# A change to a kernel

A Trainium2 kernel in raw Bass. Each change is traced through the code before it is run; then its result is given, and at the end why.

## The inputs

From the reference program:

~~~python
D_MODEL = 1024
BATCH = 1
SEQ = 512
DEPTH = 2
GRID_W = 64
CTX_LEN = 256
EPS = 1e-6
F32 = jnp.float32
A_HEADS = 4
A_HEAD_DIM = 64
A_WIDTH = A_HEADS * A_HEAD_DIM
A_CHUNK = 128
B_HEADS = 8
B_NOPE = 64
B_ROPE = 32
B_QK = B_NOPE + B_ROPE
B_V = 64
B_WIDTH = B_HEADS * B_V
B_Q_RANK = 256
B_KV_RANK = 128
B_QBLOCK = 128
ROPE_THETA = 10000.0
C_HEADS = 4
C_DK = 64
C_DV = 64
C_KWIDTH = C_HEADS * C_DK
C_WIDTH = C_HEADS * C_DV
C_CHUNK = 64
D_MIX = A_WIDTH + B_WIDTH + C_WIDTH
IN_SPLITS = (A_WIDTH, A_WIDTH, B_Q_RANK, B_KV_RANK, B_ROPE, C_KWIDTH, C_KWIDTH, C_KWIDTH, C_WIDTH, C_WIDTH)
D_IN = sum(IN_SPLITS)
SPLIT_IDX = tuple(sum(IN_SPLITS[:i + 1]) for i in range(len(IN_SPLITS) - 1))
P_HEADS = 8
P_KEY_DIM = 256
P_N_KEYS = 128
P_N_EXPERTS = P_N_KEYS * P_N_KEYS
P_TOPK = 16
P_TOKEN_BLOCK = 128
kernel_name = 'hybrid_dit_gmlp_mla_hgrn2_peer'
_drawn_inputs = setup_inputs
def setup_inputs(seed: int = 0) -> dict:
    key = jax.random.key(seed)
    ks = jax.random.split(key, 26)
    def nrm(k, shape, scale=1.0):
        return jax.random.normal(k, shape, dtype=F32) * scale
    def gain(k, shape):
        return 1.0 + 0.02 * jax.random.normal(k, shape, dtype=F32)
    return {
        'x': nrm(ks[0], (BATCH, SEQ, D_MODEL)),
        'c': nrm(ks[1], (BATCH, D_MODEL)),
        'ctx': nrm(ks[2], (BATCH, CTX_LEN, D_MODEL)),
        'c_ctx': nrm(ks[3], (D_MODEL,)),
        'ln1_w': gain(ks[4], (DEPTH, D_MODEL)),
        'ln2_w': gain(ks[5], (DEPTH, D_MODEL)),
        'w_mod': nrm(ks[6], (DEPTH, D_MODEL, 6 * D_MODEL), 0.5 * D_MODEL ** -0.5),
        'b_mod': nrm(ks[7], (DEPTH, 6 * D_MODEL), 0.02),
        'w_in': nrm(ks[8], (DEPTH, D_MODEL, D_IN), D_MODEL ** -0.5),
        'w_out': nrm(ks[9], (DEPTH, D_MIX, D_MODEL), D_MIX ** -0.5),
        'a_norm_w': gain(ks[10], (DEPTH, A_WIDTH)),
        'a_w_s': nrm(ks[11], (DEPTH, A_HEADS, A_CHUNK, A_CHUNK), A_CHUNK ** -0.5),
        'a_b_s': gain(ks[12], (DEPTH, A_HEADS, A_CHUNK)),
        'b_q_norm_w': gain(ks[13], (DEPTH, B_Q_RANK)),
        'b_w_uq': nrm(ks[14], (DEPTH, B_Q_RANK, B_HEADS * B_QK), B_Q_RANK ** -0.5),
        'b_kv_norm_w': gain(ks[15], (DEPTH, B_KV_RANK)),
        'b_w_ukv': nrm(ks[16], (DEPTH, B_KV_RANK, B_HEADS * (B_NOPE + B_V)), B_KV_RANK ** -0.5),
        'b_q_head_norm_w': gain(ks[17], (DEPTH, B_QK)),
        'b_k_head_norm_w': gain(ks[18], (DEPTH, B_QK)),
        'c_lb_logits': nrm(ks[19], (DEPTH, 2, C_KWIDTH)),
        'c_out_norm_w': gain(ks[20], (DEPTH, C_DV)),
        'p_w_q': nrm(ks[21], (DEPTH, D_MODEL, P_HEADS * P_KEY_DIM), D_MODEL ** -0.5),
        'p_sub_keys': nrm(ks[22], (DEPTH, P_HEADS, 2, P_N_KEYS, P_KEY_DIM // 2), (P_KEY_DIM // 2) ** -0.5),
        'p_u': nrm(ks[23], (DEPTH, P_N_EXPERTS, D_MODEL), D_MODEL ** -0.5),
        'p_v': nrm(ks[24], (DEPTH, P_N_EXPERTS, D_MODEL), 1.0),
    }
def setup_inputs(seed=0):
    import zlib
    import numpy as np
    out = dict(_drawn_inputs(seed))
    spreads = {}
    factors = {'a_norm_w': 2.968,
     'a_b_s': 3.076,
     'b_q_norm_w': 7.634,
     'b_kv_norm_w': 4.848,
     'b_q_head_norm_w': 7.867,
     'b_k_head_norm_w': 6.51,
     'c_out_norm_w': 3.658}
    for name, (base, spread) in spreads.items():
        noise = np.random.default_rng([zlib.crc32(name.encode()), seed]).standard_normal(out[name].shape)
        drawn = base * np.exp(spread * noise) if base else spread * noise
        out[name] = __import__('jax').numpy.asarray(drawn.astype(out[name].dtype))
    for name, factor in factors.items():
        out[name] = (out[name] * factor).astype(out[name].dtype)
    return out
~~~

## The kernel

This version passes the check below. Parts that the changes do not touch are left out, as marked.

~~~python
from collections import defaultdict
from contextlib import ExitStack
import numpy as np
import concourse.bass as bass
from concourse import mybir
P = 128
DEPTH = 2
D = 1024
KD = D // P
NCTX, NLAT = 256, 512
T = NCTX + NLAT
NTT = T // P
# ... lines 13 to 19 left out
AX = mybir.AxisListType
LAT, CTX = (NCTX, NLAT, 0), (0, NCTX, 1)
BH, BN, BR, BV = 8, 64, 32, 64
BQK = BN + BR
PH, NK, TOPK = 8, 128, 16
LEVELS = (64, 32, 16, 8, 4, 2, 1)
NLB = 7
TB = 32
NTB = T // TB
MOD_TILES = 6 * KD
MOD_FIRST = 2 * KD
MOD_LATER = DEPTH * MOD_TILES - MOD_FIRST
MOD_OWN, MOD_NEXT = (32, 16), (24, 8)
OWN0 = (MOD_FIRST, MOD_FIRST + MOD_OWN[0] + MOD_NEXT[0])
NEXT0 = tuple(n + m for n, m in zip(OWN0, MOD_OWN))
assert NEXT0[-1] + MOD_NEXT[-1] == DEPTH * MOD_TILES
# ... lines 36 to 41 left out
N_TILES = DEPTH * LAYER_TILES
# ... lines 43 to 58 left out
GATHERED = (((0, P), (P, P), (NCTX, HALF)), ((NCTX, P), (NCTX + P, HALF)))
# ... lines 60 to 82 left out
    def upto(self, sem, k=1):
        self.n[sem] += k
        return self.at(sem, self.n[sem])
# ... lines 86 to 95 left out
def build_program(nc, mod_pairs, mod_tiles, tiles, x_in, consts, params, bmod, cond, cond_rows, arow, aws, bw, keys, lblog, rope, expert_pairs, rows0, rows1, gates, out):
    sem_ctx = ExitStack()
    def semaphore(name):
        return sem_ctx.enter_context(nc.semaphore(name))
# ... lines 100 to 122 left out
    psum_V_full = semaphore("psum_V_full")
    psum_V_free = semaphore("psum_V_free")
# ... lines 125 to 130 left out
    dve_chain = semaphore("dve_chain")
# ... lines 132 to 153 left out
    khat_ready = semaphore("khat_ready")
    gx_exp = semaphore("gx_exp")
    khT_ready = semaphore("khT_ready")
    states_zero = semaphore("states_zero")
# ... lines 158 to 166 stand in the diff
    o_root = semaphore("o_root")
    units_done = semaphore("units_done")
    o_normed = semaphore("o_normed")
    bw_landed = semaphore("bw_landed")
# ... lines 171 to 207 left out
    def place(name, shape, dt=F32, offset=None):
        size = int(np.prod(shape[1:])) * 4
        if offset is None:
            offset = at[0]
            at[0] += (size + 31) // 32 * 32
        return nc.alloc_sbuf_tensor_at(name, shape, dt, offset=offset)
    xT = place("xT", [P, KD, T])
    raw = place("raw", [P, RAW, D])
    SH = at[0]
    split_hi = place("split_hi", [P, SPLIT, KD, P], F32R)
    split_lo = place("split_lo", [P, SPLIT, KD, P], F32R)
    HB = at[0]
    h_hi = place("h_hi", [P, KD, T], F32R)
    h_lo = place("h_lo", [P, KD, T], F32R)
    CW = consts.shape[1]
    cst = place("cst", [P, CW])
    mod = place("mod", [P, DEPTH * MOD_TILES, 2])
    modA = place("modA", [P, DEPTH, 2, KD, 2])
    par = place("par", [P, DEPTH, NPAR])
    bm = place("bm", [P, DEPTH * MOD_TILES])
    lb = place("lb", [P, 8, 4])
    c_raw = place("c_raw", [P, KD, 2])
    small = place("small", [P, 160])
    first_key = place("first_key", [P, 4, 2])
    ident2 = place("ident2", [P, HALF])
    RB = at[0]
    assert RB + 75520 <= nc.sbuf_usable_end, (RB + 75520, nc.sbuf_usable_end)
    def in_r(name, offset, shape, dt=F32):
        assert offset + int(np.prod(shape[1:])) * 4 <= nc.sbuf_usable_end - RB, name
        return place(name, shape, dt, RB + offset)
    o = [0]
    def const(w):
        o[0] += w
        return cst[:, o[0] - w:o[0]]
    ident, ones, bones, iota = const(P), const(P), const(P), const(P)
    iota16 = const(TOPK)
    masks = const(NLB * 64).rearrange("p (l t) -> p l t", l=NLB)
    resets = const(T + 1)
    assert o[0] == CW
    a_wsT = in_r("a_wsT", 71424, [P, 4, P])
    a_bias = in_r("a_bias", 73472, [P, 2, P])
    a_norm = in_r("a_norm", 74496, [P, 256])
    mod_w = [place("mod_w%d" % m, [P, 2, KD, P], F32, SH + 8192 * m) if m < 2 else
             in_r("mod_w%d" % m, 15360 + 8192 * (m - 2), [P, 2, KD, P]) for m in range(MOD_SLOTS)]
# ... lines 252 to 258 left out
    ci = in_r("ci", 27648, [P, NTT, 256])
    cq = in_r("cq", 33792, [P, 2, T])
    lf = in_r("lf", 39936, [P, 4, T])
    kk = in_r("kk", 52224, [P, 4, T])
    cb_f = in_r("cb_f", 0, [P, 2, T])
# ... lines 264 to 275 stand in the diff
    lvls = (place("lvl0", [P, 2, NLB, P], F32, SH), place("lvl1", [P, 2, NLB, P], F32, SH + 8192),
            place("lvl2", [P, 2, NLB, P], F32, HL + 12288))
    def halves(ap, offset, m, step):
        return bass.AP(ap.tensor, ap.offset + offset, [list(ap.ap[0]), [2 * m, P // (2 * m)], [step, 2], [1, m]])
    o_sq = in_r("o_sq", 24576, [P, T])
    o_rt = in_r("o_rt", 70656, [P, T])
    w_uq = place("w_uq", [P, 2048 + 1024], F32, SH + 18432)
    bc = in_r("bc", 27648, [P, 4, T])
    pt = in_r("pt", 39936, [P, PT_SLOTS, 2, NLAT])
    vt = place("vt", [P, NTT, BH // 2, 3 * BV], F32, SH)
    qn = in_r("qn", 52224, [P, 2, T])
    kn = in_r("kn", 58368, [P, 2, T])
    q_sq = place("q_sq", [P, T], F32, HL + 18432)
    k_sq = place("k_sq", [P, T], F32, HL + 21504)
    q_raw = place("q_raw", [P, T], F32, HL)
    q_rot = place("q_rot", [P, T], F32, HL + 3072)
    k_raw = place("k_raw", [P, T], F32, HL + 6144)
    h_rt = place("h_rt", [P, 2, T], F32, HL + 9216)
    sums = in_r("sums", 64512, [P, 2, T])
    cond_r = place("cond_r", [P, 2, D], F32, SH + 18432)
    mod_prod = place("mod_prod", [P, D], F32, SH + 18432 + 8192)
    cond_late = in_r("cond_late", 0, [P, 2, D])
    prod_late = in_r("prod_late", 8192, [P, D])
    mod_sum = place("mod_sum", [P, MOD_OWN[0], 2], F32, SH + 18432 + 12288)
# ... lines 300 to 335 left out
    W_hi, W_lo, gel, g_in, rows = [], [], [], [], []
# ... lines 337 to 344 left out
    psV = nc.alloc_psum_tensor("psV", [P, 4, 512], F32)
    psA = nc.alloc_psum_tensor("psA", [P, 4, 512], F32)
    def resident(q):
        return psV[:, q] if q < 4 else psA[:, q - 3]
    def y_bank(j, c):
        return psV[:, 0] if j == 2 else psA[:, 2 * j + c]
    IN0 = [l * LAYER_TILES for l in range(DEPTH)]
# ... lines 352 to 358 left out
    def recurrence_units(l):
        return [(hp, s, tt, tt == (s + n) // P - 1) for hp in range(2) for s, n, _ in segs_of(l, False)
                for tt in range(s // P, (s + n) // P)]
# ... lines 362 to 365 left out
        l, t = divmod(n, LAYER_TILES)
        assert t < PLAIN_TILES
        return l * PLAIN_TILES + t
    block = sem_ctx.enter_context(nc.Block())
# ... lines 370 to 375 stand in the diff
        tile_n = [0]
        passed = [0]
        fresh = [None]
        def mm(out_, lhsT, rhs, start, stop, last=False):
            ins = nc.tensor.matmul(out_, lhsT, rhs, start=start, stop=stop)
            if passed[0] and not last:
                ins.then_inc(tile_passed, passed[0])
                passed[0] = 0
            return ins
# ... lines 385 to 390 left out
        def three(out_, a_hi, a_lo, b_hi, b_lo, start, stop):
            mm(out_, a_hi, b_hi, start, False)
            mm(out_, a_hi, b_lo, False, False)
            return mm(out_, a_lo, b_hi, False, stop, last=stop)
        def feature_tile(ring, segs, banks=2):
            w = next_tile()
            ps, full, free = (psA, psum_A_full, psum_A_free) if ring == "A" else (psV, psum_V_full, psum_V_free)
# ... lines 398 to 422 left out
        def sum_rows(segs, matrix, src, steps=1, rows=P):
            f = seen.bank(psum_A_free)
            pe.wait_ge(psum_A_free, seen.upto(psum_A_free, 2))
            for b, (s, n, _) in enumerate(segs):
                for k in range(steps):
                    ins = mm(psA[0:rows, f + b, 0:n], matrix, src(k)[:, s:s + n], k == 0, k == steps - 1,
                             last=k == steps - 1)
            ins.then_inc(psum_A_full, 2)
        def modulation():
            f = seen.bank(psum_V_free)
            pe.wait_ge(psum_V_free, seen.upto(psum_V_free, 4))
# ... lines 434 to 439 left out
            ins.then_inc(psum_V_full, 4)
# ... lines 441 to 469 left out
                    feature_tile("V", own)
                    held[l].append(seen.n[psum_V_free])
                elif p not in (5, 9):
                    feature_tile("A", both if p < 4 or p in (10, 13) else own)
# ... lines 474 to 476 left out
        def gated_mlp(l):
# ... lines 478 to 480 left out
            for hp in range(2):
                f = seen.bank(psum_V_free)
                pe.wait_ge(psum_V_free, seen.upto(psum_V_free, 2))
# ... lines 484 to 490 left out
                ins.then_inc(psum_V_full, 2)
        def hgrn(l):
# ... lines 493 to 504 left out
            for i in range(NTT - 1):
                f = seen.bank(psum_V_free)
                pe.wait_ge(psum_V_free, seen.upto(psum_V_free, 2))
                for d in range(2):
                    c = (chunk_f, chunk_b)[d][i]
                    for t in range(2):
                        dt = 2 * d + t
                        ins = mm(psV[:, f, dt * P:(dt + 1) * P], khT[:, c, dt], ci[:, c, t * P:(t + 1) * P],
                                 True, True, last=dt == 3)
                ins.then_inc(psum_V_full, 2)
            pe.wait_ge(qexp_ready, seen.upto(qexp_ready))
            pe.wait_ge(state_ready, seen.upto(state_ready))
            def scores(u):
                hp, _, tt, _ = units[u]
                lvl = lvls[u % 3]
# ... lines 520 to 536 stand in the diff
                t = tt - s // P
                own_tokens = slice(tt * P, (tt + 1) * P)
                o_ = psA[:, fo, t * P:(t + 1) * P]
                ins = mm(o_, states[:, hp, tt], lf[:, hp, own_tokens], True, False, last=True)
# ... lines 541 to 555 stand in the diff
                    out_full[l].append(seen.n[psum_A_free])
                    pe.sem_inc(att_used, 1)
                else:
                    ins.then_inc(att_used, 1)
            units = recurrence_units(l)
            scores(0)
            pe.wait_ge(psum_V_full, seen.n[psum_V_free])
            pe.sem_inc(unit_passed, 1)
            for u, (_, s, tt, _) in enumerate(units):
                if u + 1 < len(units):
                    scores(u + 1)
                if tt == s // P:
                    fo = seen.bank(psum_A_free)
                    out_bank[l].append(fo)
                    pe.wait_ge(psum_A_free, seen.upto(psum_A_free, 2))
                output(u, fo)
        def attention(l):
# ... lines 573 to 576 left out
            def project_q(h):
                f = seen.bank(psum_A_free)
                pe.wait_ge(psum_A_free, seen.upto(psum_A_free, 2))
                for b, (s, n, _) in enumerate(own):
# ... lines 581 to 613 left out
            def turned_scores(h, s, n, j):
                f = seen.bank(psum_A_free)
                pe.wait_ge(psum_A_free, seen.upto(psum_A_free, 2))
                for b in range(2):
                    c = (2 * j + b) * P
                    ins = mm(psA[:, f + b, 0:n], kn[0:BQK + 1, h % 2, c:c + P], qn[0:BQK + 1, h % 2, s:s + n], True, True,
                             last=True)
# ... lines 621 to 633 left out
            pe.wait_ge(psum_V_free, seen.n[psum_V_free] + 4)
# ... lines 635 to 644 left out
            for h in range(-1, BH):
# ... lines 646 to 684 left out
                last = (0, NCTX, 0) if context else (s1, n1, 2)
# ... lines 686 to 697 left out
                feature_tile("V", segs)
# ... lines 699 to 702 left out
        def route(l):
            segs = segs_of(l, False)
            pe.wait_ge(keys_landed, seen.upto(keys_landed, 16))
            def score(t):
                pe.wait_ge(q_ready, seen.upto(q_ready))
                f = seen.bank(psum_V_free)
                pe.wait_ge(psum_V_free, seen.upto(psum_V_free, 2))
# ... lines 710 to 713 left out
                ins.then_inc(psum_V_full, 2)
            for t in range(WQ_TILES):
                feature_tile("A", segs)
# ... lines 717 to 729 left out
            pe.wait_ge(psum_V_free, seen.upto(psum_V_free, 2))
# ... lines 731 to 748 left out
            pe.sem_inc(psum_V_full, 2)
            for n in range(EX0[l], EX0[l] + EXPERT_TILES, 2):
                seen.n[raw_landed[n % RAW]] += 16
        def build_gates(l):
            tb0, tb1 = gate_blocks(l)
            assert not passed[0]
            with pe.Fori(0, (tb1 - tb0) // 2) as i:
                seen.enter(i, {oh_ready: 2 * GROUPS, oh_first: 2 * GROUPS, oh_last: GROUPS, psum_A_free: 2 * GROUPS})
                for g in range(2 * GROUPS):
# ... lines 758 to 763 left out
                    for j in range(4):
                        ins = mm(psA[:, f, j * P:(j + 1) * P], onehot[:, g % 4, 1, j], onehot[:, g % 4, 0, j], True, True,
                                 last=True)
# ... lines 767 to 770 left out
        def experts(l):
# ... lines 772 to 782 left out
            def apply_v(w, c, part, first=False, end=False):
                for i in part:
                    k, a, b, q, c0 = pieces[i]
# ... lines 786 to 823 left out
            pe.wait_ge(psum_V_free, seen.n[psum_V_free] + 4)
# ... lines 825 to 838 left out
            for j, (_, count) in enumerate(GATHERED[l]):
                for k in range(KD):
                    y_ = y_token(j)[:, k]
                    c0 = k * count
# ... lines 843 to 852 left out
        pe.sem_inc(psum_V_free, 4)
# ... lines 854 to 865 left out
        pe.wait_ge(psum_V_full, seen.n[psum_V_free])
    @block.sync
    def _(sp):
        seen = Counts()
# ... lines 870 to 939 left out
    def _(pool):
        seen = Counts()
# ... lines 942 to 950 left out
        a_weights(0)
        for b in range(2):
            seen.n[g_stored[b]] = 16
        for l in range(DEPTH):
# ... lines 955 to 960 stand in the diff
                pool.dma_start(cond_late[:], cond_rows).then_inc(cond_landed, 16)
            pool.wait_ge(mix_ready, seen.upto(mix_ready, KD))
            pool.dma_start(keysT[:], keys[l]).then_inc(keys_landed, 16)
            tb0, tb1 = gate_blocks(l)
# ... lines 965 to 968 left out
            def first_one_hots(i, last):
                for g in range(2 * GROUPS):
                    pool.wait_ge(oh_passed, seen.at(oh_passed, base + g - 2 + (2 * GROUPS * steps if last else 0)))
                    pool.wait_ge(pool_chain, seen.upto(pool_chain))
                    if not last:
# ... lines 974 to 1003 left out
            last = len(GATHERED[l]) - 1
# ... lines 1005 to 1020 left out
    def _(act):
        seen = Counts()
        seen.n[psum_A_free] = 4
        A = nc.scalar.activation
        splits = [0]
        def split_to(end):
            while splits[0] < end:
# ... lines 1028 to 1033 left out
                A(split_hi[:, n % SPLIT].rearrange("p k n -> p (k n)"), raw[:, n % RAW, :], ACT.Copy).then_inc(hi_done, 1)
# ... lines 1035 to 1065 left out
        def copy_pair(f, segs, fn, dst, rows=slice(0, P), src_rows=None, **kw):
# ... lines 1067 to 1070 left out
        def token_values(dst, segs):
            for s, n, _ in segs:
                f = seen.bank(psum_A_full)
                act.wait_ge(psum_A_full, seen.upto(psum_A_full, 2))
                A(dst[:, s // P:(s + n) // P, :].rearrange("p t c -> p (t c)"), pair(f)[:, 0:2 * n], ACT.Copy).then_inc(psum_A_free, 2)
                act.wait_ge(psum_A_free, seen.upto(psum_A_free, 2))
        def in_projection(l):
# ... lines 1078 to 1130 left out
            for t in range(2):
                copy_pair(banks[t], own, ACT.Copy, au[:, t]).then_inc(psum_A_free, 2)
                act.wait_ge(psum_A_free, seen.upto(psum_A_free, 2))
            for t in range(2):
                f, full = held[l][2 * t:2 * t + 2]
                act.wait_ge(psum_V_full, full)
                for b, (s, n, _) in enumerate(own):
                    ins = A(cg[:, t, s:s + n], psV[:, f + b, 0:n], ACT.Silu)
                ins.then_inc(psum_V_free, 2)
                act.wait_ge(psum_V_free, full + 4)
# ... lines 1141 to 1161 left out
        def hgrn(l):
            for tt in range(NTT):
                f = seen.bank(psum_A_full)
                act.wait_ge(psum_A_full, seen.upto(psum_A_full, 2))
                A(khT[:, tt].rearrange("p d n -> p (d n)"), psA[:, f, :], ACT.Copy).then_inc(psum_A_free, 2)
                act.wait_ge(psum_A_free, seen.upto(psum_A_free, 2))
            act.sem_inc(khT_ready, 1)
            for d, part in enumerate((cb_f, cb_b)):
                ins = A(lf[:, 2 * d:2 * d + 2], part[:], ACT.Exp)
            ins.then_inc(gx_exp, 1)
            act.wait_ge(gx_exp, seen.upto(gx_exp))
# ... lines 1173 to 1186 stand in the diff
        def attention(l):
            own, both = segs_of(l, False), segs_of(l, True)
            t0 = own[-1][0]
            act.wait_ge(units_done, seen.upto(units_done))
            A(k_sq[64:96, :], krx[64:96, 0, :], ACT.Square).then_inc(kr_squared, 1)
            act.wait_ge(kr_squared, seen.upto(kr_squared))
            def project_q(h):
# ... lines 1194 to 1197 left out
                for b, (s, n, _) in enumerate(own):
                    A(q_raw[0:BQK, s:s + n], psA[0:BQK, f + b, 0:n], ACT.Copy)
                    A(q_sq[0:BQK, s:s + n], psA[0:BQK, f + b, 0:n], ACT.Square)
                    ins = A(q_rot[64:96, s:s + n], psA[96:128, f + b, 0:n], ACT.Copy)
                ins.then_inc(psum_A_free, 2)
                act.wait_ge(psum_A_free, seen.upto(psum_A_free, 2))
            def project_k(h):
                f = seen.bank(psum_A_full)
                act.wait_ge(psum_A_full, seen.upto(psum_A_full, 2))
                for b, (s, n, _) in enumerate(both):
                    A(k_raw[0:BN, s:s + n], psA[0:BN, f + b, 0:n], ACT.Copy)
# ... lines 1209 to 1212 left out
            def roots(hp=None):
# ... lines 1214 to 1225 left out
                if hp is not None:
                    f = seen.bank(psum_A_full)
                    act.wait_ge(psum_A_full, seen.upto(psum_A_full, 2))
                    if l or hp:
                        act.wait_ge(o_normed, 2 * l + hp)
# ... lines 1231 to 1317 left out
        def mix_high(chunks):
            for k in chunks:
                act.wait_ge(mix_lo, seen.upto(mix_lo))
                A(h_hi[:, k, T0[0]:T], mixF[:, k, T0[0]:T], ACT.Copy).then_inc(mix_ready, 1)
                act.wait_ge(mix_ready, seen.upto(mix_ready))
        def route(l):
            segs = segs_of(l, False)
            for t in range(WQ_TILES):
# ... lines 1326 to 1328 left out
                copy_pair(f, segs, ACT.Copy, q_hp[:, t % 2]).then_inc(psum_A_free, 2)
                act.wait_ge(psum_A_free, seen.upto(psum_A_free, 2))
                act.sem_inc(q_ready, 1)
            for j in range(len(GATHERED[l])):
                f = seen.bank(psum_A_full)
                act.wait_ge(psum_A_full, seen.upto(psum_A_full, 2))
                A(h_token(j), as_h(psA[:, f:f + 2, :].rearrange("p b n -> p (b n)"), j), ACT.Copy).then_inc(psum_A_free, 2)
                act.wait_ge(psum_A_free, seen.upto(psum_A_free, 2))
            act.sem_inc(htok_ready, 1)
            for tt in route_order(l):
# ... lines 1339 to 1345 left out
                A(idxT[:, :, tt * P:(tt + 1) * P],
                                psA[:, f, 0:384].rearrange("p (j t) -> p j t", j=3), ACT.Copy).then_inc(psum_A_free, 1)
# ... lines 1348 to 1352 left out
        def build_gates(l):
# ... lines 1354 to 1362 left out
            def move_gates(i, count):
                for b in range(2):
                    act.wait_ge(g_stored[b], seen.at(g_stored[b], seen.n[g_stored[b]]))
                    seen.n[g_stored[b]] += 16
                    for g in range(b * GROUPS, (b + 1) * GROUPS):
# ... lines 1368 to 1373 left out
                        A(g_buf[:, b, :, 4 * (g - b * GROUPS):4 * (g - b * GROUPS) + 4],
                          psA[:, f, :].rearrange("p (t i) -> p i t", t=4), ACT.Copy).then_inc(psum_A_free, 1)
# ... lines 1376 to 1379 left out
            A(minus_gate[:, start:tb1 * TB], idxT[:, 2, start:tb1 * TB], ACT.Copy, scale=-1.0).then_inc(act_chain, 1)
# ... lines 1381 to 1389 left out
        def experts(l):
# ... lines 1391 to 1396 left out
            def high(c, s):
# ... lines 1398 to 1400 left out
                A(W_hi[l][:, c], gel[l][:, c], ACT.Copy).then_inc(whi_ready, 1)
            unit = [0]
            def weigh(count):
                for _ in range(count):
# ... lines 1405 to 1412 left out
                    A(w, w, ACT.Copy, scale=pick_g[:, u:u + 1]).then_inc(pick_gated, 1)
# ... lines 1414 to 1470 left out
    def _(dve):
        seen = Counts()
        seen.n[psum_V_free] = 4
        V = nc.vector
        splits = [0]
        def split_one():
# ... lines 1477 to 1483 left out
            V.tensor_tensor(split_lo[:, n % SPLIT].rearrange("p k n -> p (k n)"), raw[:, n % RAW, :],
                            split_hi[:, n % SPLIT].rearrange("p k n -> p (k n)").bitcast(F32), ALU.subtract).then_inc(lo_done, 1)
# ... lines 1486 to 1539 left out
        def value_squares(l):
            t0 = segs_of(l, False)[-1][0] // P
            dve.wait_ge(av_squared, seen.upto(av_squared))
            V.tensor_reduce(small[:, 4 * t0:24], av_sq[:, t0:].rearrange("p t (h c) -> p (t h) c", c=64), AX.X, ALU.add).then_inc(a_sums, 1)
            dve.wait_ge(a_sums, seen.upto(a_sums))
        def value_norm(l):
# ... lines 1546 to 1548 left out
            V.tensor_tensor(v4, v4, small[:, 24 + 4 * t0:48].unsqueeze(2).broadcast_to([P, 24 - 4 * t0, 64]), ALU.mult).then_inc(dve_chain, 1)
            dve.wait_ge(dve_chain, seen.upto(dve_chain))
            dve.wait_ge(aw_landed, seen.upto(aw_landed, 48))
            V.tensor_tensor(av[:, t0:], av[:, t0:], a_norm[:].unsqueeze(1).broadcast_to([P, NTT - t0, 256]), ALU.mult).then_inc(vn_ready, 1)
# ... lines 1553 to 1568 left out
        def in_projection(l):
# ... lines 1570 to 1583 left out
            for sem in (psum_V_full, psum_V_free):
                seen.n[sem] += 4
        def gated_mlp(l):
            segs = segs_of(l, False)
            for hp in range(2):
                f = seen.bank(psum_V_full)
                dve.wait_ge(psum_V_full, seen.upto(psum_V_full, 2))
                for b, (s, n, _) in enumerate(segs):
                    ins = V.tensor_tensor(mixF[:, hp, s:s + n].rearrange("p (t c) -> p t c", c=P),
                                          psV[:, f + b, 0:n].rearrange("p (t c) -> p t c", c=P),
                                          a_bias[:, hp].unsqueeze(1).broadcast_to([P, n // P, P]), ALU.add)
                ins.then_inc(psum_V_free, 2)
                dve.wait_ge(psum_V_free, seen.upto(psum_V_free, 2))
            t0 = segs[-1][0]
            V.tensor_tensor(mixF[:, 0:2, t0:T], mixF[:, 0:2, t0:T], au[:, :, t0:T], ALU.mult)
        def hgrn(l):
            own = segs_of(l, False)
            units = recurrence_units(l)
            def log_decays(u):
                hp, _, tt, _ = units[u]
# ... lines 1604 to 1618 stand in the diff
            log_decays(0)
            log_decays(1)
            gated_mlp(l)
            V.tensor_tensor(kk_sum[:], kk[:, 0:2], kk[:, 2:4], ALU.add).then_inc(dve_chain, 1)
            dve.wait_ge(dve_chain, seen.upto(dve_chain))
# ... lines 1624 to 1632 left out
            for d in range(2):
                ins = V.tensor_tensor(lf[:, 2 * d:2 * d + 2, t0:T], lf[:, 2 * d:2 * d + 2, t0:T], cq[:, :, t0:T], ALU.mult)
# ... lines 1635 to 1637 left out
            for i in range(NTT - 1):
                f = seen.bank(psum_V_full)
                dve.wait_ge(psum_V_full, seen.upto(psum_V_full, 2))
                for d in range(2):
                    order = chunk_f if d == 0 else chunk_b
                    c, nxt = order[i], order[i + 1]
                    for t in range(2):
                        dt = 2 * d + t
                        for r in (slice(0, 64), slice(64, 128)):
                            ins = V.scalar_tensor_tensor(
                                states[r, dt, nxt, r], states[r, dt, c, r], small[r, 52 + 6 * dt + c:53 + 6 * dt + c],
                                psV[r, f, dt * P + r.start:dt * P + r.stop], ALU.mult, ALU.add)
                ins.then_inc(psum_V_free, 2)
                dve.wait_ge(psum_V_free, seen.upto(psum_V_free, 2))
            dve.sem_inc(state_ready, 1)
            def decayed(u):
                hp, _, tt, _ = units[u]
                lvl = lvls[u % 3]
                c0 = tt * P
                dve.wait_ge(lvl_exp, seen.upto(lvl_exp))
                for li, m in enumerate(LEVELS):
                    k3 = halves(lvl[:, 0, li], 0, m, m)
                    V.tensor_tensor(k3, k3, halves(kk[:, hp, c0:c0 + P], 0, m, 2 * T + m), ALU.mult)
                V.tensor_tensor(lvl[:, 1], lvl[:, 1], cq[:, hp, c0:c0 + P].unsqueeze(1).broadcast_to([P, NLB, P]),
                                ALU.mult).then_inc(qk_ready, 1)
                dve.wait_ge(qk_ready, seen.upto(qk_ready))
# ... lines 1664 to 1678 stand in the diff
                if not end:
                    return
                f = out_bank[l][groups[0]]
                groups[0] += 1
                n = (tt + 1) * P - s
                dve.wait_ge(psum_A_full, out_full[l][groups[0] - 1])
                o_ = mixF[:, 6 + hp, s:s + n]
                V.tensor_copy(o_, psA[:, f, 0:n]).then_inc(dve_chain, 1)
                dve.wait_ge(dve_chain, seen.upto(dve_chain))
                V.tensor_tensor(o_, o_, psA[:, f + 1, 0:n], ALU.add).then_inc(psum_A_free, 2)
# ... lines 1689 to 1699 left out
            dve.wait_ge(att_used, seen.upto(att_used, 2))
            collect(len(units) - 1)
            dve.wait_ge(unit_passed, seen.upto(unit_passed, 3))
            dve.sem_inc(units_done, 1)
        def attention(l):
# ... lines 1705 to 1721 left out
            V.tensor_tensor(krx[R, 0], krx[R, 0], krx[R, 1], ALU.add).then_inc(dve_chain, 1)
            dve.wait_ge(dve_chain, seen.upto(dve_chain))
            N = slice(0, 64)
            def project(h, part):
# ... lines 1726 to 1732 left out
                else:
# ... lines 1734 to 1736 left out
                    V.tensor_tensor(q_raw[R, t0:T], q_raw[R, t0:T], q_rot[R, t0:T], ALU.add).then_inc(dve_chain, 1)
# ... lines 1738 to 1741 left out
            def row_max(b, q):
# ... lines 1743 to 1748 left out
                V.tensor_reduce(dst, src, AX.X, ALU.max, negate=True).then_inc(negmax_ready, 1)
                dve.wait_ge(negmax_ready, seen.upto(negmax_ready))
            def divide(hp):
                dve.wait_ge(acc_free, 1 + l * BH + 2 * hp + 2)
# ... lines 1753 to 1759 left out
            def modulate(h, call):
# ... lines 1761 to 1770 left out
                V.tensor_tensor_reduce(w, w, cond_late[:, 1], 1.0, 0.0, ALU.mult, ALU.add, mod_sum[:, i, 1:2]).then_inc(mod_passed, 1)
# ... lines 1772 to 1804 left out
            V.tensor_tensor(mod[:, n, :], mod_sum[:, 0:MOD_OWN[l]], bm[:, n].unsqueeze(2).broadcast_to([P, MOD_OWN[l], 2]),
                            ALU.add).then_inc(dve_chain, 1)
# ... lines 1807 to 1811 left out
        def mix_split(l, chunks):
            t0 = segs_of(l, False)[-1][0]
            for k in chunks:
# ... lines 1815 to 1818 left out
                V.tensor_tensor(h_lo[:, k, t0:T], mixF[:, k, t0:T], mix_r[:, i, t0:T].bitcast(F32), ALU.subtract).then_inc(mix_lo, 1)
                dve.wait_ge(mix_lo, seen.upto(mix_lo))
        def add_gated(l, part, k, f, segs, banks=2):
# ... lines 1822 to 1824 left out
            ins.then_inc(psum_V_free, banks)
            dve.wait_ge(psum_V_free, seen.upto(psum_V_free, banks))
        def x_signal():
            dve.sem_inc(x_ready, 1)
        def route(l):
            segs = segs_of(l, False)
            tts = [(b, tt, tt - s // P) for b, (s, n, _) in enumerate(segs) for tt in range(s // P, (s + n) // P)]
            for t in range(WQ_TILES):
                split_to(min(WQ0[l] + t + 3, EX0[l]))
                f = seen.bank(psum_V_full)
                dve.wait_ge(psum_V_full, seen.upto(psum_V_full, 2))
# ... lines 1836 to 1844 left out
                ins.then_inc(psum_V_free, 2)
                dve.wait_ge(psum_V_free, seen.upto(psum_V_free, 2))
# ... lines 1847 to 1857 left out
            for tt in route_order(l):
# ... lines 1859 to 1902 left out
                V.tensor_tensor(best[:], best[:], small[:, 128:136].unsqueeze(2).broadcast_to([P, PH, TOPK]), ALU.subtract).then_inc(cand_raw, 1)
                dve.wait_ge(cand_raw, seen.upto(cand_raw))
                for two in range(2):
                    V.tensor_tensor(eq[:], ab_f[:, two].unsqueeze(2).broadcast_to([P, P, TOPK]),
                                             iota16.unsqueeze(1).broadcast_to([P, P, TOPK]), ALU.is_equal).then_inc(dve_chain, 1)
                    dve.wait_ge(dve_chain, seen.upto(dve_chain))
                    e4 = eq[:].rearrange("p (h k) a -> p h k a", h=PH)
                    V.tensor_tensor(e4, e4, sit[:, :, two, :].unsqueeze(2).broadcast_to([P, PH, TOPK, TOPK]), ALU.mult).then_inc(dve_chain, 1)
                    dve.wait_ge(dve_chain, seen.upto(dve_chain))
                    V.tensor_tensor(eq_sum[:, :, 0:8], eq[:, :, 0:8], eq[:, :, 8:16], ALU.add).then_inc(dve_chain, 1)
                    dve.wait_ge(dve_chain, seen.upto(dve_chain))
                    V.tensor_tensor(eq_sum[:, :, 8:12], eq_sum[:, :, 0:4], eq_sum[:, :, 4:8], ALU.add).then_inc(dve_chain, 1)
                    dve.wait_ge(dve_chain, seen.upto(dve_chain))
                    V.tensor_tensor(eq_sum[:, :, 12:14], eq_sum[:, :, 8:10], eq_sum[:, :, 10:12], ALU.add).then_inc(dve_chain, 1)
                    dve.wait_ge(dve_chain, seen.upto(dve_chain))
                    V.tensor_tensor(sel[:, two], eq_sum[:, :, 12], eq_sum[:, :, 13], ALU.add).then_inc(dve_chain, 1)
                    dve.wait_ge(dve_chain, seen.upto(dve_chain))
                dve.wait_ge(cand_exp, seen.upto(cand_exp))
                V.tensor_reduce(small[:, 136:144], best[:], AX.X, ALU.add).then_inc(dve_chain, 1)
# ... lines 1922 to 1925 left out
                if tt in starts:
                    j = starts.index(tt)
                    count = GATHERED[l][j][1]
                    half = slice(0, count)
                    h1 = PH * count // P
                    for part, (i_, g_) in enumerate(((pick_i[half, j * PICKS:j * PICKS + count], pick_g[half, j * PICKS:j * PICKS + count]),
                                                     (spare_i[half], spare_g[half]))[0:P // count]):
                        c0 = slice(part * count, (part + 1) * count)
                        hs = slice(part * h1, (part + 1) * h1)
# ... lines 1935 to 1941 left out
                V.tensor_tensor(sel[:, 2].rearrange("p (h k) -> p h k", h=PH), best[:],
                                small[:, 136:144].unsqueeze(2).broadcast_to([P, PH, TOPK]), ALU.mult).then_inc(sel_ready, 1)
                dve.wait_ge(sel_ready, seen.upto(sel_ready))
            f = seen.bank(psum_V_full)
            dve.wait_ge(psum_V_full, seen.upto(psum_V_full, 2))
            n = slice(NEXT0[l], NEXT0[l] + MOD_NEXT[l])
            V.tensor_tensor(mod[:, n, :], psV[:, f, 0:2 * MOD_NEXT[l]].rearrange("p (n j) -> p n j", j=2),
                            bm[:, n].unsqueeze(2).broadcast_to([P, MOD_NEXT[l], 2]), ALU.add).then_inc(psum_V_free, 2)
            dve.wait_ge(psum_V_free, seen.upto(psum_V_free, 2))
# ... lines 1951 to 1970 left out
        def experts(l):
# ... lines 1972 to 1980 left out
            def low(c, s):
                dve.wait_ge(whi_ready, seen.upto(whi_ready))
                V.tensor_tensor(W_lo[l][:, c], gel[l][:, c], W_hi[l][:, c].bitcast(F32),
                                ALU.subtract).then_inc(w_ready, 1)
# ... lines 1985 to 1987 left out
            def dot(u):
# ... lines 1989 to 1992 left out
                V.tensor_tensor_reduce(row, row, h_token(j), 1.0, 0.0, ALU.mult, ALU.add, pick_w[:, u:u + 1]).then_inc(dot_done, 1)
# ... lines 1994 to 2051 left out
            for j, (t0, count) in enumerate(GATHERED[l]):
                dve.wait_ge(y_full, seen.upto(y_full))
                which = 0 if t0 >= NCTX else 1
                for k in range(KD):
                    c0 = k * count
# ... lines 2057 to 2070 left out
        V.tensor_tensor(lb[:, 4, :], lb[:, 1, :], lb[:, 2, :], ALU.subtract).then_inc(dve_chain, 1)
# ... lines 2072 to 2084 left out
        V.tensor_tensor(mod[:, n:MOD_FIRST, :], mod_sum[:, 0:MOD_FIRST - n],
                        bm[:, n:MOD_FIRST].unsqueeze(2).broadcast_to([P, MOD_FIRST - n, 2]), ALU.add).then_inc(dve_chain, 1)
        dve.wait_ge(dve_chain, seen.upto(dve_chain))
        f = seen.bank(psum_V_full)
        dve.wait_ge(psum_V_full, seen.upto(psum_V_full, 4))
        V.tensor_tensor(mod[:, 0:n, :], psV[:, f, 0:2 * n].rearrange("p (n j) -> p n j", j=2),
                        bm[:, 0:n].unsqueeze(2).broadcast_to([P, n, 2]), ALU.add).then_inc(psum_V_free, 4)
        dve.wait_ge(psum_V_free, seen.upto(psum_V_free, 4))
        def norm_scales(l, w):
            name = ("ln1", "ln2")[w]
            scale = mod[:, l * MOD_TILES + w * 24 + 8:l * MOD_TILES + w * 24 + 16, :]
            V.scalar_tensor_tensor(modA[:, l, w], scale, 1.0,
                                   par[:, l, PAR[name]:PAR[name] + 8].unsqueeze(2).broadcast_to([P, KD, 2]),
                                   ALU.add, ALU.mult).then_inc(dve_chain, 1)
            dve.wait_ge(dve_chain, seen.upto(dve_chain))
        dve.wait_ge(lb_exp, seen.upto(lb_exp))
        V.tensor_tensor(lb[:, 2, :], lb[:, 3, :], lb[:, 4, :], ALU.add).then_inc(dve_chain, 1)
# ... lines 2102 to 2108 left out
        for l in range(DEPTH):
# ... lines 2110 to 2115 left out
            for t in range(OUT_TILES):
                split_to(OUT0[l] + t + 3)
                f = seen.bank(psum_V_full)
                dve.wait_ge(psum_V_full, seen.upto(psum_V_full, 2))
# ... lines 2120 to 2128 left out
def shape_constants():
    p = np.arange(P)
    ident = np.eye(P)
    ones = np.ones((P, P))
    bones = (p[:, None] // 64 == p[None, :] // 64).astype(float)
    iota = np.broadcast_to(p[None, :], (P, P))
    iota16 = np.broadcast_to(np.arange(TOPK)[None, :], (P, TOPK))
    s, t = np.arange(64)[:, None], np.arange(64)[None, :]
    masks = np.zeros((P, NLB, 64))
    for li, m in enumerate(LEVELS[1:]):
        same = s // (2 * m) == t // (2 * m)
        masks[:, li] = np.tile(same & (s // m % 2 != t // m % 2), (2, 1))
    masks[:, NLB - 1] = np.tile(s == t, (2, 1))
    resets = np.broadcast_to((np.arange(T + 1) % P != 0)[None, :], (P, T + 1))
    f32 = np.float32
    n = np.arange(NLAT)
# ... lines 2145 to 2149 left out
    rope = np.zeros((BR, 2, 2, T))
# ... lines 2151 to 2153 left out
    parts = [ident, ones, bones, iota, iota16, masks.reshape(P, -1), resets]
    return np.ascontiguousarray(np.concatenate(parts, axis=1).astype(f32)), rope.reshape(BR, 4, T).astype(f32)
# ... lines 2156 to 2165 left out
    A = np.asarray
# ... lines 2167 to 2242 left out
~~~

## The check

Each version is built for the chip and then run in the instruction-level simulator with its race detector on. The run must end, and the outputs must be finite and agree with the reference within bounds. A version can fail by a data race, a semaphore race, a deadlock, NaN or inf, wrong values, a read of memory that it has not written, or a refusal by the build. The simulator fills memory that was never written with NaN and refuses most reads of bytes that still belong to an earlier tile.

## Change 1, to the kernel above

~~~diff
--- before.py
+++ after.py
@@ -158,9 +158,10 @@
     state_ready = semaphore("state_ready")
     qexp_ready = semaphore("qexp_ready")
     lvl_raw = semaphore("lvl_raw")
+    lvl_raw_b = semaphore("lvl_raw_b")
     lvl_exp = semaphore("lvl_exp")
     qk_ready = semaphore("qk_ready")
-    att_ready = semaphore("att_ready")
+    far_ready = semaphore("far_ready")
     att_used = semaphore("att_used")
     unit_passed = semaphore("unit_passed")
     osq_ready = semaphore("osq_ready")
@@ -264,12 +265,12 @@
     cb_b = in_r("cb_b", 64512, [P, 2, T])
     cb = [cb_f[:, 0], cb_f[:, 1], cb_b[:, 0], cb_b[:, 1]]
     av_sq = in_r("av_sq", 12288, [P, NTT, 256])
-    attm = in_r("attm", 70656, [P, 2, NLB, 64])
+    attm = in_r("attm", 70656, [P, 2, 2, NLB, 64])
     kk_sum = in_r("kk_sum", 6144, [P, 2, T])
     mixF = place("mixF", [P, KD, T], F32, HB)
     HL = HB + KD * T * 4
     au = place("au", [P, 2, T], F32, HB + 6144)
-    att = place("att", [P, 2, 2, 2, 64], F32, HB + 6144)
+    far_att = place("far_att", [P, 2, 2, 64], F32, HB + 6144)
     cg = place("cg", [P, 2, T], F32, HB + 12288)
     states = place("states", [P, 4, NTT, P], F32, HL)
     khT = place("khT", [P, NTT, 4, P], F32, HL + 12288)
@@ -370,6 +371,8 @@
     held = [[] for _ in range(DEPTH)]
     out_full = [[] for _ in range(DEPTH)]
     out_bank = [[] for _ in range(DEPTH)]
+    score_full = [[] for _ in range(DEPTH)]
+    score_bank = [[] for _ in range(DEPTH)]
     @block.tensor
     def _(pe):
         seen = Counts()
@@ -520,17 +523,20 @@
                 pe.wait_ge(qk_ready, seen.upto(qk_ready))
                 f = seen.bank(psum_V_free)
                 pe.wait_ge(psum_V_free, seen.upto(psum_V_free, 2))
-                for hd in range(2):
-                    r = slice(64 * hd, 64 * hd + 64)
-                    for half in range(2):
-                        hs = slice(64 * half, 64 * half + 64)
-                        other = slice(64 - 64 * half, 128 - 64 * half)
-                        cs = slice(tt * P + 64 * half, tt * P + 64 * half + 64)
-                        for li in range(1, NLB):
-                            mm(psV[hs, f + hd, (li - 1) * 64:li * 64], lvl[r, 0, li, hs], lvl[r, 1, li, hs], True, True)
-                        mm(psV[hs, f + hd, 384:448], kk_sum[r, hp, cs], cq[r, hp, cs], True, True)
-                        ins = mm(psV[hs, f + hd, 448:512], lvl[r, 0, 0, hs], lvl[r, 1, 0, other], True, True,
-                                 last=hd == 1 and half == 1)
+                score_bank[l].append(f)
+                score_full[l].append(seen.n[psum_V_free])
+                corners = [(hd, half) for half in range(2) for hd in range(2)]
+                rows = [slice(64 * hd, 64 * hd + 64) for hd in range(2)]
+                for li in range(1, NLB):
+                    for hd, half in corners:
+                        mm(psV[rows[half], f + hd, (li - 1) * 64:li * 64], lvl[rows[hd], 0, li, rows[half]],
+                           lvl[rows[hd], 1, li, rows[half]], True, True)
+                for hd, half in corners:
+                    cs = slice(tt * P + 64 * half, tt * P + 64 * half + 64)
+                    mm(psV[rows[half], f + hd, 384:448], kk_sum[rows[hd], hp, cs], cq[rows[hd], hp, cs], True, True)
+                for hd, half in corners:
+                    ins = mm(psV[rows[half], f + hd, 448:512], lvl[rows[hd], 0, 0, rows[half]],
+                             lvl[rows[hd], 1, 0, rows[1 - half]], True, True, last=hd == 1 and half == 1)
                 ins.then_inc(psum_V_full, 2)
             def output(u, fo):
                 hp, s, tt, end = units[u]
@@ -541,15 +547,22 @@
                 if u + 1 < len(units):
                     ins.then_inc(unit_passed, 1)
                 mm(o_, states[:, 2 + hp, tt], lf[:, 2 + hp, own_tokens], False, False)
-                pe.wait_ge(att_ready, seen.upto(att_ready))
-                for hd in range(2):
+                pe.wait_ge(psum_V_free, score_full[l][u] + 4)
+                corners = [(hd, half) for half in range(2) for hd in range(2)]
+                for li in range(NLB):
+                    for hd, half in corners:
+                        h = 2 * hp + hd
+                        hs = slice(64 * half, 64 * half + 64)
+                        c0 = t * P + 64 * half
+                        mm(psA[64 * hd:64 * hd + 64, fo + half, c0:c0 + 64], ci[hs, tt, h * 64:(h + 1) * 64],
+                           attm[hs, u % 2, hd, li], half == 1 and li == 0, half == 1 and li == NLB - 1, last=True)
+                pe.wait_ge(far_ready, seen.upto(far_ready))
+                for hd, half in corners:
                     h = 2 * hp + hd
-                    for half in range(2):
-                        hs = slice(64 * half, 64 * half + 64)
-                        for far in range(2):
-                            c0 = t * P + 64 * (half ^ far)
-                            ins = mm(psA[64 * hd:64 * hd + 64, fo + half, c0:c0 + 64], ci[hs, tt, h * 64:(h + 1) * 64],
-                                     att[hs, u % 2, far, hd], half == 1, half == 1 or far == 1, last=True)
+                    hs = slice(64 * half, 64 * half + 64)
+                    c0 = t * P + 64 * (1 - half)
+                    ins = mm(psA[64 * hd:64 * hd + 64, fo + half, c0:c0 + 64], ci[hs, tt, h * 64:(h + 1) * 64],
+                             far_att[hs, u % 2, hd], half == 1, True, last=True)
                 if end:
                     ins.then_inc(psum_A_full, 2)
                     pe.wait_ge(psum_A_full, seen.n[psum_A_free])
@@ -955,6 +968,19 @@
             pool.wait_ge(proj_ready, seen.upto(proj_ready))
             pool.memset(states[:], 0.0).then_inc(states_zero, 1)
             pool.dma_start(w_uq[:], bw[l]).then_inc(bw_landed, 16)
+            units_before = sum(len(recurrence_units(j)) for j in range(l))
+            for u, (hp, _, tt, _) in enumerate(recurrence_units(l)):
+                lvl = lvls[u % 3]
+                if u == 2:
+                    pool.wait_ge(state_ready, l + 1)
+                if u >= 3:
+                    pool.wait_ge(unit_passed, units_before + u - 2)
+                b = cb[2 + hp][:, tt * P:(tt + 1) * P]
+                for li, m in enumerate(LEVELS):
+                    ref = b.rearrange("p (b t) -> p b t", t=2 * m)[:, :, m:m + 1]
+                    ins = nc.gpsimd.tensor_tensor(halves(lvl[:, 1, li], 0, m, m - NLB * P), halves(b, 0, m, m),
+                                                  ref.unsqueeze(2).broadcast_to([P, P // (2 * m), 2, m]), ALU.subtract)
+                ins.then_inc(lvl_raw_b, 1)
             pool.wait_ge(units_done, seen.upto(units_done))
             pool.dma_start(bc[64:96], rope).then_inc(rope_landed, 16)
             if MOD_OWN[l]:
@@ -1173,14 +1199,23 @@
             def decays(u):
                 lvl = lvls[u % 3]
                 act.wait_ge(lvl_raw, seen.upto(lvl_raw))
+                act.wait_ge(lvl_raw_b, seen.upto(lvl_raw_b))
                 A(lvl[:, 0], lvl[:, 0], ACT.Exp, scale=-1.0)
                 A(lvl[:, 1], lvl[:, 1], ACT.Exp).then_inc(lvl_exp, 1)
                 act.wait_ge(lvl_exp, seen.upto(lvl_exp))
             units = recurrence_units(l)
+            units_before = sum(len(recurrence_units(j)) for j in range(l))
+            def far_scores(u):
+                f = score_bank[l][u]
+                act.wait_ge(psum_V_full, score_full[l][u])
+                if u >= 2:
+                    act.wait_ge(att_used, units_before + u - 1)
+                A(far_att[:, u % 2], psV[:, f:f + 2, 448:512], ACT.Copy).then_inc(far_ready, 1)
             decays(0)
             for u, (hp, s, tt, end) in enumerate(units):
                 if u + 1 < len(units):
                     decays(u + 1)
+                far_scores(u)
                 if end:
                     seen.n[psum_A_full] += 2
                     seen.n[psum_A_free] += 2
@@ -1604,15 +1639,11 @@
                 lvl = lvls[u % 3]
                 if u >= 3:
                     dve.wait_ge(unit_passed, seen.upto(unit_passed))
+                b = cb[hp][:, tt * P:(tt + 1) * P]
                 for li, m in enumerate(LEVELS):
-                    for d in range(2):
-                        b = cb[2 * d + hp][:, tt * P:(tt + 1) * P]
-                        b3 = b.rearrange("p (b t) -> p b t", t=2 * m)
-                        ref = b3[:, :, m - 1:m] if d == 0 else b3[:, :, m:m + 1]
-                        to_k_then_q = halves(lvl[:, 0, li], 0, m, NLB * P + m)
-                        to_q_then_k = halves(lvl[:, 1, li], 0, m, m - NLB * P)
-                        ins = V.tensor_tensor(to_k_then_q if d == 0 else to_q_then_k, halves(b, 0, m, m),
-                                              ref.unsqueeze(2).broadcast_to([P, P // (2 * m), 2, m]), ALU.subtract)
+                    ref = b.rearrange("p (b t) -> p b t", t=2 * m)[:, :, m - 1:m]
+                    ins = V.tensor_tensor(halves(lvl[:, 0, li], 0, m, NLB * P + m), halves(b, 0, m, m),
+                                          ref.unsqueeze(2).broadcast_to([P, P // (2 * m), 2, m]), ALU.subtract)
                 ins.then_inc(lvl_raw, 1)
                 dve.wait_ge(lvl_raw, seen.upto(lvl_raw))
             dve.wait_ge(proj_ready, seen.upto(proj_ready))
@@ -1664,15 +1695,11 @@
             def scores(u):
                 f = seen.bank(psum_V_full)
                 dve.wait_ge(psum_V_full, seen.upto(psum_V_full, 2))
-                V.tensor_tensor(attm[:], psV[:, f:f + 2, 0:448].rearrange("p h (l t) -> p h l t", l=NLB),
-                                masks.unsqueeze(1).broadcast_to([P, 2, NLB, 64]), ALU.mult).then_inc(dve_chain, 1)
-                dve.wait_ge(dve_chain, seen.upto(dve_chain))
                 if u >= 2:
                     dve.wait_ge(att_used, seen.upto(att_used))
-                V.tensor_copy(att[:, u % 2, 1], psV[:, f:f + 2, 448:512]).then_inc(psum_V_free, 2)
-                V.tensor_reduce(att[:, u % 2, 0], attm[:].rearrange("p h l t -> p h t l"), AX.X, ALU.add).then_inc(att_ready, 1)
+                V.tensor_tensor(attm[:, u % 2], psV[:, f:f + 2, 0:448].rearrange("p h (l t) -> p h l t", l=NLB),
+                                masks.unsqueeze(1).broadcast_to([P, 2, NLB, 64]), ALU.mult).then_inc(psum_V_free, 2)
                 dve.wait_ge(psum_V_free, seen.upto(psum_V_free, 2))
-                dve.wait_ge(att_ready, seen.upto(att_ready))
             groups = [0]
             def collect(u):
                 hp, s, tt, end = units[u]
~~~

### Trace

1. The hunks, in order.
- Semaphores: `lvl_raw_b` and `far_ready` added, `att_ready` removed.
- Buffers: `attm` gains a leading axis of 2 at RB+70656; `att` becomes `far_att` [P,2,2,64] at HB+6144.
- Lists `score_full`, `score_bank` added.
- PE `scores`: same matmuls into `psV[.., f + hd]`, reordered with `hd` innermost; records `f` and the count.
- PE `output`: waits on `psum_V_free` and `far_ready`; one matmul per level from `attm`, then four from `far_att`, into `psA` banks `fo`, `fo+1`.
- Pool: backward log-decays into `lvls`, waits on `state_ready`, `unit_passed`, increments `lvl_raw_b`.
- ACT: `decays` waits `lvl_raw_b`; new `far_scores` copies `psV[:, f:f + 2, 448:512]` to `far_att`.
- DVE `log_decays`: only the forward half stays.
- DVE `scores`: one multiply into `attm[:, u % 2]` that increments `psum_V_free`; the copy, the reduce and `att_ready` go.

2. Size of `attm`. 2·2·7·64·4 = 7168 bytes, RB+70656 to RB+77824. The standing assert guarantees only `RB + 75520`. `in_r` asserts against `nc.sbuf_usable_end - RB`. RB starts from `at[0]` and depends on RAW, SPLIT and NPAR, all left out, so the total cannot be formed. The tensor grows 2304 bytes beyond the guaranteed end; a refusal is open but not shown. The new range also covers `a_bias` (73472..74496, already overlapped by the old 70656..74240) and `a_norm` (74496..75520). DVE reads `a_bias` in `gated_mlp` and `a_norm` in `value_norm`, with `dve_chain` and `state_ready` steps lying before `scores`. The reload by `a_weights` is left out.

3. Who reads the score banks now? PE: `ins.then_inc(psum_V_full, 2)` ends `scores(u)`, and `score_full[l][u] = seen.n[psum_V_free]` after the `upto`, call it N. DVE starts at `seen.n[psum_V_free] = 4`, so N is the value `psum_V_full` reaches when this pair is written (the old line `pe.wait_ge(psum_V_full, seen.n[psum_V_free])` uses the same equality).
- DVE: `dve.wait_ge(psum_V_full, seen.upto(psum_V_full, 2))` = N, then reads `psV[:, f:f + 2, 0:448]`.
- ACT: `act.wait_ge(psum_V_full, score_full[l][u])` = N, then reads `psV[:, f:f + 2, 448:512]`.
Both cover all 128 partitions of banks f and f+1.

4. Does anything order these two reads? Unit 0 by hand. ACT runs `decays(0)`, `decays(1)`, `far_scores(0)`; its waits are `lvl_raw`, `lvl_raw_b`, `lvl_exp`, `psum_V_full` ≥ N. DVE `scores(0)` waits only on `psum_V_full` ≥ N; no DVE line in the diff waits on `far_ready`, which only PE consumes. ACT does not wait on `psum_V_free` ≥ N+4, which the DVE multiply raises. PE issues `scores(1)` before `output(0)`, but nothing ACT has waited on at that point derives from DVE `scores(0)`: `lvl_raw` for unit 1 came from `log_decays(1)`, issued before `gated_mlp`. The DVE loop order (lines 1689 to 1699) is left out. Even if DVE runs `decayed(1)` first, waiting `lvl_exp` from `decays(1)`, that increment precedes `far_scores(0)` and says nothing about the copy. For u ≥ 2 both add a wait on `att_used` at the same unit (ACT `units_before + u - 1`; DVE's running count is u−1 within layer 0), released by the same PE increment. The Trainium skill, "PSUM — Partial Sum Buffer", states that two engines on one bank and quadrant at once collide, a ScalarE read with a VectorE read included and at disjoint columns too. Before the change both reads sat on DVE. The two reads are unordered from unit 0 of layer 0: a bank conflict.

5. Does the freeing of the pair cover ACT's read? Before, `tensor_copy` of columns 448:512 raised `psum_V_free`. Now only the DVE multiply does. With four banks taken in pairs, `scores(u+2)` reuses the banks of unit u. PE order: `scores(0)`, `scores(1)`, `output(0)`, `scores(2)`. `output(0)` holds `pe.wait_ge(far_ready, seen.upto(far_ready))`, raised on completion of the ACT copy, before `scores(2)` issues. At the last unit, `output` also waits `far_ready` before attention touches `psV`. That wait closes the overwrite.

6. PE `scores`, reordered: consecutive matmuls alternate `hd`, so row tile 0 writes bank f and row tile 64 writes bank f+1. The two row tiles never share a bank. Every matmul is `True, True`, so the clearing of bits loses nothing.

7. PE `output` flags. Bank `fo` (half 0): the states matmul starts with `True` over 128 partitions, all later half-0 matmuls add with start False; columns t·128..+63 get 7 levels, columns +64..+127 get the far term. Bank `fo+1` (half 1): `li == 0` starts per `hd`, hd 0 clearing quadrants 0–1 and hd 1 quadrants 2–3, which are independent; levels 1 to 6 add. The far matmul with `half == 1` starts afresh on columns t·128..+63, clearing bits but leaving the data of +64..+127. Row tiles: half 1 uses rows 64..127 and bank `fo+1` only; half 0 rows 0..63 and bank `fo`. The sum over levels moves from DVE to PSUM with the same terms. `psum_V_free` ≥ N+4 is DVE's increment for unit u, so `attm[hs, u % 2]` is written before it is read.

8. Slots of `attm` and `far_att`. Slot u%2 is rewritten at u+2 after `att_used` ≥ u+1, the end of `output(u)`. Layer 0 has 12 units; for layer 1 `units_before` = 12, and u = 2 waits 13. Consistent with one increment per unit. `far_att` lies over `au` and `mixF[:, 2]`; `au` is last read in DVE `gated_mlp`, before `qk_ready` → PE `scores(0)` → `psum_V_full` → ACT. The chain holds.

9. Pool writes. Operands are SBUF fp32, legal for GpSimd; inputs and output share partitions. DVE writes lvl[0] first halves and lvl[1] second halves; Pool writes lvl[1] first halves and, by step m−896, lvl[0] second halves: disjoint. u = 0, 1 follow `proj_ready`, the same wait DVE uses before `log_decays(0)`. u = 2 overlays `khT`, read by PE before `state_ready` ≥ l+1. u = 3 waits `unit_passed` ≥ 1, the `pe.sem_inc` after `scores(0)` completes; per layer 1 + 11 = 12 increments, matching `units_before`. The writer of `cb_b` is left out. ACT waits `lvl_raw_b` once per unit, 12 against 12. No wait cycle appears: Pool u = 2 needs `state_ready`, which needs no ACT `decays`.

10. Weighing. A build refusal from the size of `attm` would come first, yet no printed line shows it. The unordered ScalarE and VectorE reads of banks f and f+1 are shown by printed lines, exist on every schedule, and arise at unit 0. Counts, flags and slots close. The forecast is a PSUM bank conflict reported as a data race, with a refusal for space as the second possibility.

Verdict before the run: it fails with a data race (chance of passing: 17 in 100).

### Result

The version failed with a data race.

~~~text
PsumBankConflict: PSUM bank conflict (core 0): DVE READ(psV) and the earlier Activation READ(psV) both use PSUM bank 2, partitions 0-31, and nothing orders them: the earlier instruction is Activation instruction #116 and engine DVE is only synchronized with Activation instructions through #115.
Prior Instruction I-12398 : ACT Activation wait:S[psum_V_full]>=24 out=[dt.float32@far_att_94_set:[[256, 128], [1, 128]]] in=[dt.float32@psV_set+1472:[[2048, 128], [512, 2], [1, 64]], 0, 1, 0] func=ActivationFunctionType.Copy  update:S[far_ready]++1
Current Instruction I-20807 : DVE TensorTensor out=[dt.float32@attm_90_set:[[1792, 128], [1, 896]]] in=[dt.float32@psV_set+1024:[[2048, 128], [512, 2], [1, 448]], dt.float32@cst_55_set+528:[[1745, 128], [0, 2], [1, 448]]] op=AluOpType.mult  update:S[psum_V_free]+=2
~~~

## Trying a fix

Step 4 found it: Activation #116 (`far_ready`, `psum_V_full>=24`) and the DVE multiply read bank 2 unordered; `lvl_exp` reaches only #115. A repair can order the reads; making DVE wait on `far_ready` also lets `psum_V_free` cover both.

~~~diff
--- before.py
+++ after.py
@@ -1698,4 +1698,5 @@
                 if u >= 2:
                     dve.wait_ge(att_used, seen.upto(att_used))
+                dve.wait_ge(far_ready, seen.upto(far_ready))
                 V.tensor_tensor(attm[:, u % 2], psV[:, f:f + 2, 0:448].rearrange("p h (l t) -> p h l t", l=NLB),
                                 masks.unsqueeze(1).broadcast_to([P, 2, NLB, 64]), ALU.mult).then_inc(psum_V_free, 2)
~~~

DVE counts one `far_ready` per unit, as PE does, so each multiply follows its copy. The main risk is a wait cycle: the copy of unit u follows `decays(u + 1)`. The message has DVE synchronized through #115, likely `decays(1)`, so `decayed(1)` likely precedes `scores(0)` and no cycle forms. A hidden semaphore race remains possible. That weighs less than the closed conflict. Chance of passing: 80 in 100.

The patched version passed the check.

The run confirms that the missing order between the two reads was the fault, and that neither a wait cycle nor a semaphore race arises in it; the patched version was not run on a chip. The patch cures it with one edge: the copy and the multiply, which may not read these banks at the same time in any case, now run in a fixed order. That `lvl_exp` carries #115 rests on left-out DVE lines. ACT could instead wait on `psum_V_free` at `score_full[l][u] + 4`, if the left-out DVE order allows.

## Why change 1 failed

The rule: two engines may not access one PSUM bank and quadrant unordered, even when both only read and the columns are disjoint; the Trainium skill, "PSUM — Partial Sum Buffer", states it. In the original kernel DVE read both column ranges, so there was one reader.

A chip would be harmed when the reads overlap: that page measured a `PSUM_COLLISION` error and wrong read data for this pairing; this kernel on a chip: not run.

The trace in hindsight. Step 4 decided it, by the real cause. Step 1 miscounts the level matmuls: `output` issues four per level from `attm`, one for each entry of `corners`. The space doubt of steps 2 and 10 is settled: the build accepted `attm` at 7168 bytes, ending at RB+77824. The counts of step 8, the Pool loop of step 9 and the start flags of step 7 stand in the patched version, which settles them for the simulator only. The wait that step 5 relies on still stands, and `psum_V_free` now follows the ACT copy as well.

Left-out lines carried step 2 (RB, the `a_weights` reload), step 4 (DVE loop order), steps 8 and 9 (12 units, from `segs_of`; the writer of `cb_b`). Step 9's 12 for every layer is not shown: `segs_of(l, False)` may be shorter in layer 1, but `units_before` needs only layer 0's count, and one increment per unit balances for any number of units.

To carry over. When a change moves part of a PSUM evacuation to a second engine, check that a wait, direct or through other engines, orders the accesses of the two engines to each bank and quadrant that both touch. A shared wait on the producer's semaphore does not order them, and disjoint columns do not help.
